# A change to a kernel

A Trainium2 kernel in Tile. Each change is traced through the code before it is run; then its result is given, and at the end why.

## The inputs

From the reference program:

~~~python
D_MODEL = 1024
BATCH = 1
SEQ = 256
DEPTH = 1
PLE_DIM = 256
MIX_WIDTH = D_MODEL
HG_WIDTH = D_MODEL // 2
HG_HEADS = 4
HG_DK = HG_WIDTH // HG_HEADS
HG_DV = HG_WIDTH // HG_HEADS
HG_CHUNK = 64
SB_WIDTH = MIX_WIDTH - HG_WIDTH
SB_HEADS = 8
SB_DH = SB_WIDTH // SB_HEADS
SB_BLOCK = 128
D_FF = -(-8 * D_MODEL // (3 * 256)) * 256
IN_COLS = 4 * HG_WIDTH + 3 * SB_WIDTH
EPS = 1e-6
D_MIX = D_MODEL
D_LRU = D_MIX // 2
LRU_HEADS = 8
LRU_HEAD_DIM = D_LRU // LRU_HEADS
CONV_WIDTH = 4
LRU_C = 8.0
D_GLA = D_MIX - D_LRU
GLA_HEADS = 4
GLA_DV = D_GLA // GLA_HEADS
GLA_DK = GLA_DV // 2
GLA_GATE_RANK = 16
GLA_GATE_NORM = 16.0
GLA_CHUNK = 64
N_GROUPS = 4
EXPERTS_PER_GROUP = 8
N_EXPERTS = N_GROUPS * EXPERTS_PER_GROUP
TOP_K = 2
D_EXPERT = D_MODEL // 2
MOE_BLOCK = 256
D_IN_PROJ = 2 * D_LRU + 2 * GLA_HEADS * GLA_DK + 2 * D_GLA + GLA_GATE_RANK
_drawn_inputs = setup_inputs
def setup_inputs(seed=0):
    out = dict(first_inputs(seed))
    for name, value in second_inputs(seed + 1).items():
        if name != "x":
            out[name + "_2"] = value
    return out
def setup_inputs(seed=0):
    import zlib
    import numpy as np
    out = dict(_drawn_inputs(seed))
    spreads = {}
    factors = {'conv_b_2': 3.393,
     'lru_br_2': 23.312,
     'lru_bi_2': 7.56,
     'gla_ba_2': 8.0,
     'b_coarse_2': 28.581,
     'b_fine_2': 8.0}
    for name, (base, spread) in spreads.items():
        noise = np.random.default_rng([zlib.crc32(name.encode()), seed]).standard_normal(out[name].shape)
        drawn = base * np.exp(spread * noise) if base else spread * noise
        out[name] = __import__('jax').numpy.asarray(drawn.astype(out[name].dtype))
    for name, factor in factors.items():
        out[name] = (out[name] * factor).astype(out[name].dtype)
    return out
~~~

## The kernel

This version passes the check below. Parts that the changes do not touch are left out, as marked.

~~~python
from contextlib import ExitStack
import concourse.bass as bass
import concourse.tile as tile
from concourse import mybir
from concourse._compat import with_exitstack
F32 = mybir.dt.float32
F32R = mybir.dt.float32r
BF16 = mybir.dt.bfloat16
I32 = mybir.dt.int32
AF = mybir.ActivationFunctionType
ALU = mybir.AluOpType
AX = mybir.AxisListType
PSUM = bass.MemoryType.PSUM
SP = mybir.EngineType.SP
P = 128
EPS = 1e-6
NEG = -1e30
# ... lines 18 to 24 stand in the diff
    dbg = dbg or (lambda name, ap: None)
    V, S, G, T = nc.vector, nc.scalar, nc.gpsimd, nc.tensor
    def pool(stack, name, bufs=1, **kw):
        return stack.enter_context(tc.tile_pool(name=name, bufs=bufs, reuse_waits="tile", **kw))
    const = pool(ctx, "const")
    res = pool(ctx, "res", 2)
    small = pool(ctx, "small", 4)
    ps = pool(ctx, "ps", 8, space=PSUM)
    dram = ctx.enter_context(tc.tile_pool(name="dram", bufs=1, space=bass.MemoryType.DRAM))
# ... lines 34 to 40 stand in the diff
        return f"{s}_{uid[0]}"
    def pst():
        return ps.tile([P, 512], F32, tag="ps", name=nm("ps"))
    def fl(t):
        return t.rearrange("p a t -> p (a t)")
    def kview(w):
        return w.rearrange("(j p) c -> p j c", p=P)
    raw_p = pool(st1, "wraw", 4)
    spl_p = pool(st1, "wspl", 2)
    w_in, w_ada = kview(d["w_in"][0]), kview(d["w_ada_2"][0])
    w_o, w_gu = kview(d["w_out"][0]), kview(d["w_gate_up"][0])
# ... lines 52 to 69 left out
    for i, sl in enumerate(SLABS):
# ... lines 71 to 90 left out
    def split(hi, lo, src, lo_eng=None):
# ... lines 92 to 94 left out
        lo_eng.tensor_tensor(lo, src, hi.bitcast(F32), op=ALU.subtract)
    def advance(n_load, n_split):
        while st["loaded"] < min(n_load, len(plan)):
            key, src, shape, _ = plan[st["loaded"]]
# ... lines 99 to 102 left out
        while st["split"] < min(n_split, len(plan)):
            key, src, shape, two = plan[st["split"]]
            if two:
                hi = spl_p.tile([P] + shape, F32R, tag="whi", name=nm("whi"))
                lo = spl_p.tile([P] + shape, F32R, tag="wlo", name=nm("wlo"))
# ... lines 108 to 117 left out
    x0 = res.tile([P, 2, 1024], F32, tag="res", name="x0")
    xin = d["x"][0].rearrange("(a p) f -> p a f", p=P)
    for a in range(2):
        nc.sync.dma_start(x0[:, a, :], xin[:, a, :])
    def bcast_row(src, pl=None, eng=None, n=1024):
# ... lines 123 to 129 stand in the diff
    G.memset(ones, 1.0)
    G.affine_select(out=ident, in_=ones, compare_op=ALU.is_equal, fill=0.0, base=0,
                    pattern=[[-1, P]], channel_multiplier=1)
    sel4 = big.tile([P, 8, 32], F32, name="sel4", bufs=1)
# ... lines 134 to 136 left out
    vec = const.tile([64, P], F32, name="vec")
# ... lines 138 to 151 left out
    for name, src, n in vsrc:
        nc.sync.dma_start(vec[r0:r0 + n, :], src)
        vcols[name] = (r0, n)
        r0 += n
    col = const.tile([P, 64], F32, name="col")
    def vcol(name, i=0, n=1):
        a = vcols[name][0] + i
        return col[:, a:a + n]
    def rsqrt_cols(ss, n, inv):
        m = small.tile([P, n], F32, tag=f"rm{n}", name=nm("rm"))
# ... lines 162 to 175 stand in the diff
            self.c = c
            self.ss = small.tile([P, 2, c], F32, tag=f"ssq{c}", name=nm("ssq"))
        def add(self, a, i, src, junk):
            S.activation(junk, src, AF.Square, accum_out=self.ss[:, a, i:i + 1])
        def rsqrt(self, n):
            s2 = self.ss[:, :, 0]
            if self.c > 1:
# ... lines 183 to 204 stand in the diff
        T.matmul(o, l[1], r[0], start=False, stop=stop)
    def fm_half(o, w, u, m):
        for j in range(8):
# ... lines 208 to 225 left out
    def weave(main, fill, every=1, count=1):
        for i, _ in enumerate(main):
            if i % every == every - 1:
                for _ in range(count):
                    next(fill, None)
# ... lines 231 to 242 stand in the diff
    oT_lo = op_.tile([P, 8, 256], F32R, name="oT_lo")
    mix_stack = ExitStack()
    mp = pool(mix_stack, "mix")
    mp2 = pool(mix_stack, "mix2", 2)
    it_t = mp.tile([P, P], I32, name="it_t")
    G.iota(it_t, [[1, P]], base=0, channel_multiplier=0)
    it_s = mp.tile([P, P], I32, name="it_s")
    G.iota(it_s, [[0, P]], base=0, channel_multiplier=1)
    xor = mp.tile([P, P], I32, name="xor")
    V.tensor_tensor(xor, it_t, it_s, op=ALU.bitwise_xor)
    G.affine_select(out=xor, in_=xor, compare_op=ALU.is_gt, fill=0, base=0,
                    pattern=[[1, P]], channel_multiplier=-1)
# ... lines 255 to 258 left out
        V.tensor_scalar(lmask[h], xor, float(h), None, op0=ALU.is_ge)
# ... lines 260 to 264 left out
    G.affine_select(out=negm, in_=negm, compare_op=ALU.is_gt, fill=NEG, base=0,
                    pattern=[[-1, P]], channel_multiplier=1)
# ... lines 267 to 301 left out
        S.activation(fl(KR[g]), pf, AF.Sigmoid, scale=-1.0)
# ... lines 303 to 311 left out
        V.tensor_tensor(fl(q0[g]), sq, pq, op=ALU.mult)
        V.tensor_tensor(fl(QD[g]), fl(q0[g]), fl(f[g]), op=ALU.mult)
# ... lines 314 to 330 left out
        for dst, i in ((sv, SV), (vi, HI)):
# ... lines 332 to 406 left out
        pc = pst()
# ... lines 408 to 427 left out
    scale = 64 ** -0.5
    sb_at = {}
    def sb_scores():
        for hp in range(4):
# ... lines 432 to 443 left out
                be = mp2.tile([P, 384], F32, tag="be", name=nm("be"))
# ... lines 445 to 454 left out
            for r in range(2):
                pt = pst()
# ... lines 457 to 462 left out
    def sb_out():
        for g in range(2):
# ... lines 465 to 477 left out
            for m in range(2):
                i = 2 * g + m
                src = o2[:, m * 256:(m + 1) * 256]
# ... lines 481 to 519 left out
    def mod_row(n, pl=None):
        i = mod_names.index(n)
        return bcast_row(mod_d[0, 1024 * i:1024 * i + 1024], pl)
# ... lines 523 to 536 left out
    s4 = small.tile([P, 4], F32, tag="s4", name="s4", bufs=1)
    V.tensor_reduce(s4, ssq.rearrange("p w a g -> p (w a) g"), axis=AX.X, op=ALU.add)
    rs4 = rsqrt_cols(s4, 4, 1.0 / 512)
# ... lines 540 to 546 stand in the diff
    mixt = mop.tile([P, 2, 1024], F32, name="mixt")
    ssm = SumSq(4)
    for cb in range(4):
        w = take("out", 256 * cb)
        top, bot = pst(), pst()
        tm_pair(top, w, (oT_hi, oT_lo), range(0, 4))
        tm_pair(bot, w, (oT_hi, oT_lo), range(4, 8))
        cs_ = slice(256 * cb, 256 * cb + 256)
        for a in range(2):
            dst = mixt[:, a, cs_]
            S.activation(dst, top[:, 256 * a:256 * a + 256], AF.Copy, scale=rs4[:, a:a + 1])
            V.scalar_tensor_tensor(dst, bot[:, 256 * a:256 * a + 256], rs4[:, 2 + a:3 + a], dst,
                                   op0=ALU.mult, op1=ALU.add)
            junk = mop2.tile([P, 256], F32, tag="jk", name=nm("jk"))
            ssm.add(a, cb, dst, junk)
        G.tensor_tensor(mixt[:, :, cs_], mixt[:, :, cs_], w_post[:, cs_].unsqueeze(1).to_broadcast([P, 2, 256]),
                        op=ALU.mult)
    modB = modulation(MOD_B)
    next(modB)
    next(modB)
# ... lines 567 to 585 stand in the diff
    hid_hi = fp.tile([P, 22, 256], F32R, name="hid_hi")
    hid_lo = fp.tile([P, 22, 256], F32R, name="hid_lo")
    def gate_up(i):
        pg = pst()
        fm_pair(pg, take("gu", 256 * i), uT)
        pu = pst()
        fm_pair(pu, take("gu", 2816 + 256 * i), uT)
        sl = fp2.tile([P, 512], F32, tag="sl", name=nm("sl"))
        S.activation(sl, pg, AF.Silu)
        V.tensor_tensor(sl, sl, pu, op=ALU.mult)
        split(fl(hid_hi[:, 2 * i:2 * i + 2, :]), fl(hid_lo[:, 2 * i:2 * i + 2, :]), sl)
# ... lines 597 to 599 left out
    for i, n in enumerate(("lru_wr_2", "lru_wi_2")):
        G.memset(bd[i], 0.0)
        src = d[n][0].rearrange("(a two) i j -> two i a j", two=2)
# ... lines 603 to 616 left out
    gmask = c2.tile([P, P], I32, name="gmask")
    G.memset(gmask, 1)
    G.affine_select(out=gmask, in_=gmask, compare_op=ALU.is_ge, fill=0, base=0,
                    pattern=[[1, P]], channel_multiplier=-1)
# ... lines 621 to 624 left out
    S.activation(lm[:, 0:4], lm[:, 0:4], AF.Exp, scale=-1.0)
    S.activation(lm[:, 0:4], lm[:, 0:4], AF.Ln, bias=1.0)
    V.tensor_scalar(lm[:, 4:8], lam, -1.0, 0.0, op0=ALU.mult, op1=ALU.max)
# ... lines 628 to 658 stand in the diff
    p_sb = fp.tile([P, 2, 256], F32, name="p_sb")
    nc.sync.dma_start(p_sb, d["p"][0, 0].rearrange("(a p) f -> p a f", p=P))
    acc = [[pst() for n in range(2)] for a in range(2)]
# ... lines 662 to 671 left out
    for a in range(2):
        for n in range(2):
            junk = fp2.tile([P, 512], F32, tag="sl", name=nm("jk"))
            ssy.add(a, n, acc[a][n], junk)
    pT = [fp.tile([P, 2, 256], F32R, name=f"pT{i}") for i in range(2)]
    pt = pst()
# ... lines 678 to 681 left out
    V.tensor_tensor(fl(pT[1]), pt, fl(pT[0]).bitcast(F32), op=ALU.subtract)
    rs = ssy.rsqrt(1024)
    h2 = res.tile([P, 2, 1024], F32, tag="res", name="h2")
    for a in range(2):
        for n in range(2):
            cs_ = slice(512 * n, 512 * n + 512)
# ... lines 688 to 692 left out
    pp1 = pool(ple, "ple", side="right")
    pp2 = pool(ple, "ple2", 2, side="right")
    pps = pp1.tile([P, 2, 1024], F32, name="pps")
    for a in range(2):
        for n in range(2):
            po = pst()
            for k in range(2):
                mm3(po, (pT[0][:, k, a * P:(a + 1) * P], pT[1][:, k, a * P:(a + 1) * P]),
                    (wpp[0][:, k, 512 * n:512 * n + 512], wpp[1][:, k, 512 * n:512 * n + 512]),
                    k == 0, k == 1)
            S.copy(pps[:, a, 512 * n:512 * n + 512], po)
    drain(modulation(MOD_C))
    hT = transposed(h2)
# ... lines 706 to 713 stand in the diff
        po = pst()
        tm_pair(po, w, hT)
        sgm = pp2.tile([P, 2, 256], F32, tag="sgm", name=nm("sgm"))
        S.activation(fl(sgm), po, AF.Sigmoid)
        cs_ = slice(256 * cb, 256 * cb + 256)
        V.tensor_tensor(sgm, sgm, pps[:, :, cs_], op=ALU.mult)
# ... lines 720 to 736 stand in the diff
    def load_expert(i, e, k):
        j = wsrc[k].shape[1] // P
        nc.sync.dma_start(W[3 * (i % 3) + k], wsrc[k][e].rearrange("o (p j) f -> p (o j f)", j=j))
    def open_w(n):
        wp = pool(mo, nm("mw"), side="right")
        for i in range(len(W), len(W) + n):
            W.append(wp.tile([P, 4096], F32, name=f"mw{i}"))
            if i < 3 * N_STATIC:
                load_expert(i // 3, slice(i // 3, i // 3 + 1), i % 3)
    mts = ExitStack()
# ... lines 747 to 753 stand in the diff
    gp = pool(gla, "gla")
    pl = pst()
    for a in range(2):
        for j in range(8):
            mm3(pl[:, 16 * a:16 * a + 16], (uT[0][:, j, a * P:(a + 1) * P], uT[1][:, j, a * P:(a + 1) * P]),
                (wlh[:, j, :], wll[:, j, :]), j == 0, j == 7)
    glt = gp.tile([P, 32], F32, name="glt")
    V.tensor_copy(glt, pl[:, :32])
    pl = pst()
    for a in range(2):
        T.transpose(pl[0:16, a * P:(a + 1) * P], glt[:, 16 * a:16 * a + 16], ident)
# ... lines 765 to 777 left out
    S.activation(fl(la), fl(la), AF.Exp, scale=-1.0)
    S.activation(fl(la), fl(la), AF.Ln, bias=1.0)
    V.tensor_tensor(fl(mn), fl(mn), fl(la), op=ALU.subtract)
    bcum = la
    V.tensor_tensor_scan(fl(bcum), rst_gl, fl(mn), 0.0, op0=ALU.mult, op1=ALU.add)
# ... lines 783 to 788 left out
    S.activation(fl(eb), fl(bcum), AF.Exp, scale=1.0 / 16)
    S.activation(fl(enb), fl(bcum), AF.Exp, scale=-1.0 / 16)
    S.activation(fl(ebl), fl(ebl), AF.Exp, scale=1.0 / 16)
    eb4 = fl(eb).rearrange("p (c i) -> p c i", i=64)
    kneg, kdec = enb, ebl
    V.tensor_tensor(fl(kneg), pk, fl(enb), op=ALU.mult)
    V.tensor_tensor(fl(kdec), pk, fl(ebl), op=ALU.mult)
# ... lines 796 to 802 left out
    for g in range(2):
        px = pst()
# ... lines 805 to 815 left out
    def slabs2():
        for g in range(2):
            pv = pst()
# ... lines 819 to 823 left out
        for g in range(2):
# ... lines 825 to 829 left out
            for a in range(2):
                dst = sgo[:, a, 256 * g:256 * g + 256]
# ... lines 832 to 863 left out
    def lru_gate(w, dst, bn):
        for g in range(2):
            pr = pst()
# ... lines 867 to 870 left out
    def mixers2():
        yield
        pt = pst()
# ... lines 874 to 883 left out
        G.tensor_tensor(fl(ig), fl(ig), fl(xc), op=ALU.mult)
# ... lines 885 to 888 left out
        for c in range(3):
# ... lines 890 to 897 left out
            for r in range(2):
                rr, cr = slice(64 * r, 64 * r + 64), slice(r * P, (r + 1) * P)
# ... lines 900 to 905 left out
        G.tensor_tensor(fl(rg), fl(av), fl(av), op=ALU.mult)
        yield
        V.scalar_tensor_tensor(fl(tv_), fl(rg), 1.0, fl(tv_), op0=ALU.add, op1=ALU.mult)
# ... lines 909 to 911 left out
        for a in range(2):
            po = pst()
# ... lines 914 to 923 left out
            for hh in range(4):
                junk = gp.tile([P, P], F32, tag="junk", name=nm("junk"))
                S.activation(junk, po[:, hh * P:(hh + 1) * P], AF.Square,
                             accum_out=ss8[:, 4 * a + hh:4 * a + hh + 1])
            og_ps.append(po)
            yield
        G.tensor_tensor(fl(tv_), fl(tv_), fl(ig), op=ALU.mult)
        G.memset(av[:, :, 0:1], 0.0)
        V.tensor_tensor_scan(fl(ig), fl(av), fl(tv_), 0.0, op0=ALU.mult, op1=ALU.add)
# ... lines 933 to 945 left out
    for j in range(0, 4, 2):
        pt = pst()
        for k in range(2):
            for a in range(2):
                T.transpose(pt[:, k * 256 + a * P:k * 256 + (a + 1) * P],
                            sgo[:, a, (j + k) * P:(j + k + 1) * P], ident)
        hi_ = fl(mT_hi[:, 4 + j:6 + j, :])
        S.copy(hi_, pt)
        V.tensor_tensor(fl(mT_lo[:, 4 + j:6 + j, :]), pt, hi_.bitcast(F32), op=ALU.subtract)
# ... lines 955 to 957 left out
    gla.close()
    lru.close()
    advance(len(plan), 0)
    open_w(3)
    xs = ExitStack()
# ... lines 963 to 970 stand in the diff
        tm_pair(po, w, (mT_hi, mT_lo))
        cs_ = slice(256 * cb, 256 * cb + 256)
# ... lines 973 to 1205 stand in the diff
        S.activation(xg.rearrange("p j s -> p (j s)"), x3[:, a], AF.Square, accum_out=ssf)
        rs = rsqrt_cols(ssf, 1, 1.0 / 1024)
        V.scalar_tensor_tensor(x3[:, a], x3[:, a], rs, rowF, op0=ALU.mult, op1=ALU.mult)
        nc.sync.dma_start(out[0].rearrange("(a p) f -> p a f", p=P)[:, a, :], x3[:, a])
    mo.close()
_INS = [
    "x", "p", "attn_pre_norm", "w_in", "hg_lower_gamma", "hg_out_norm", "sb_out_norm", "w_out",
    "attn_post_norm", "ffn_pre_norm", "w_gate_up", "w_down", "ffn_post_norm", "ple_proj",
    "ple_gate", "c_2", "w_ada_2", "b_ada_2", "g_mix_2", "g_ffn_2", "g_final_2", "w_in_2",
    "conv_w_2", "conv_b_2", "lru_wr_2", "lru_br_2", "lru_wi_2", "lru_bi_2", "lru_lambda_2",
    "gla_wa2_2", "gla_ba_2", "gla_gnorm_2", "w_out_2", "w_coarse_2", "b_coarse_2", "w_fine_2",
# ... lines 1217 to 1234 left out
~~~

## The check

Each version is built for the chip and then run in the instruction-level simulator with its race detector on. The run must end, and the outputs must be finite and agree with the reference within bounds. A version can fail by a data race, a semaphore race, a deadlock, NaN or inf, wrong values, a read of memory that it has not written, or a refusal by the build. The simulator fills memory that was never written with NaN and refuses most reads of bytes that still belong to an earlier tile. Tile gives a tile its slot at its first write; tiles of one tag take their slots in the order in which the code first writes them, while other ready work may be reordered; a deadlock over slots is found when the kernel is built. The race detector takes semaphore waits and drains, with what follows from them, as order. Queue order serves between TensorE's matmuls and transposes, except in the row-tile case below; on another engine it does not order a compute instruction's write after an earlier compute instruction's read, whatever the distance. It also counts as data races, when nothing orders them, two engines on one PSUM bank and 32-partition quadrant, reads included; two matmuls from different row tiles of one tiling mode into one bank and quadrant; and two Pool instructions in which different Q7 cores both read or both write the same 16 partitions, the cores being counted from each operand's start partition. A wait on an engine's compute instruction covers its earlier compute instructions. Most reads of SBUF or PSUM bytes last written under another tensor's name are refused, padding included.

## Change 1, to the kernel above

~~~diff
--- before.py
+++ after.py
@@ -18,7 +18,7 @@
 N_EXP = 32
 MAXPOS = 40
 N_STATIC = 3
-MIN_PAIRS = 5
+MINPOS = 8
 @with_exitstack
 def blocks_kernel(ctx: ExitStack, tc: tile.TileContext, d, out, dbg=None):
     nc = tc.nc
@@ -34,7 +34,7 @@
     mod_d = dram.tile([1, 6144], F32, name="mod_d")
     st1 = ctx.enter_context(ExitStack())
     big = pool(st1, "big", 2)
-    rows = pool(st1, "rows", 3)
+    rows = pool(st1, "rows", 2)
     uid = [0]
     def nm(s):
         uid[0] += 1
@@ -123,7 +123,9 @@
         t = (pl or rows).tile([P, n], F32, tag="row" if pl is None else nm("rowt"), name=nm("row"))
         (eng or nc.sync).dma_start(t, src.partition_broadcast(P))
         return t
-    w_pre = bcast_row(d["attn_pre_norm"][0])
+    npre = const.tile([16, P], F32, name="npre")
+    for i, n in enumerate(("attn_pre_norm", "ffn_pre_norm")):
+        nc.sync.dma_start(npre[8 * i:8 * i + 8, :], d[n][0].rearrange("(a p) -> a p", p=P))
     advance(3, 0)
     ident = const.tile([P, P], F32, name="ident")
     ones = const.tile([P, P], F32, name="ones")
@@ -162,14 +164,20 @@
         V.tensor_scalar(m, ss, inv, EPS, op0=ALU.mult, op1=ALU.add)
         ti = small.tile([P, n], I32, tag=f"ri{n}", name=nm("ri"))
         V.tensor_scalar(ti, m.bitcast(I32), 1, None, op0=ALU.logical_shift_right)
+        mh = small.tile([P, n], F32, tag=f"rh{n}", name=nm("rh"))
+        V.tensor_scalar(mh, m, -0.5, None, op0=ALU.mult)
         y = small.tile([P, n], F32, tag=f"ry{n}", name=nm("ry"))
         V.tensor_scalar(y.bitcast(I32), ti, -1.0, float(0x5F3759DF), op0=ALU.mult, op1=ALU.add)
         t = small.tile([P, n], F32, tag=f"rt{n}", name=nm("rt"))
         for _ in range(3):
-            V.tensor_tensor(t, y, y, op=ALU.mult)
-            V.tensor_tensor(t, t, m, op=ALU.mult)
-            V.tensor_scalar(t, t, -0.5, 1.5, op0=ALU.mult, op1=ALU.add)
-            V.tensor_tensor(y, y, t, op=ALU.mult)
+            if n <= 2:
+                for i in range(n):
+                    c = slice(i, i + 1)
+                    V.scalar_tensor_tensor(t[:, c], y[:, c], mh[:, c], y[:, c], op0=ALU.mult, op1=ALU.mult)
+            else:
+                V.tensor_tensor(t, y, y, op=ALU.mult)
+                V.tensor_tensor(t, t, mh, op=ALU.mult)
+            V.scalar_tensor_tensor(y, t, 1.5, y, op0=ALU.add, op1=ALU.mult)
         return y
     class SumSq:
         def __init__(self, c):
@@ -183,22 +191,42 @@
                 s2 = small.tile([P, 2], F32, tag="ss2", name=nm("ss2"))
                 V.tensor_reduce(s2, self.ss, axis=AX.X, op=ALU.add)
             return rsqrt_cols(s2, 2, 1.0 / n)
-    def transposed(src):
+    def transposed(src, fac=None, off=None, pl=None):
         hi = big.tile([P, 8, 256], F32R, tag="uTh", name=nm("uTh"), bufs=1)
         lo = big.tile([P, 8, 256], F32R, tag="uTl", name=nm("uTl"), bufs=1)
-        for j in range(0, 8, 2):
-            pt = pst()
+        pts = [pst() for j in range(4)]
+        for a in range(2):
+            for j in range(8):
+                T.transpose(pts[j // 2][:, j % 2 * 256 + a * P:j % 2 * 256 + (a + 1) * P],
+                            src[:, a, j * P:(j + 1) * P], ident)
+        for j, pt in zip(range(0, 8, 2), pts):
+            if fac is None:
+                h = fl(hi[:, j:j + 2, :])
+                S.copy(h, pt)
+                V.tensor_tensor(fl(lo[:, j:j + 2, :]), pt, h.bitcast(F32), op=ALU.subtract)
+                continue
             for k in range(2):
-                for a in range(2):
-                    T.transpose(pt[:, k * 256 + a * P:k * 256 + (a + 1) * P],
-                                src[:, a, (j + k) * P:(j + k + 1) * P], ident)
-            h = fl(hi[:, j:j + 2, :])
-            S.copy(h, pt)
-            V.tensor_tensor(fl(lo[:, j:j + 2, :]), pt, h.bitcast(F32), op=ALU.subtract)
+                i, p_ = j + k, pt[:, k * 256:(k + 1) * 256]
+                if off is None:
+                    S.activation(hi[:, i, :], p_, AF.Copy, scale=fac[:, i:i + 1])
+                    V.scalar_tensor_tensor(lo[:, i, :], p_, fac[:, i:i + 1], hi[:, i, :].bitcast(F32),
+                                           op0=ALU.mult, op1=ALU.subtract)
+                else:
+                    S.activation(hi[:, i, :], p_, AF.Identity, scale=fac[:, i:i + 1], bias=off[:, i:i + 1])
+                    t = pl.tile([P, 256], F32, tag="aff", name=nm("aff"), bufs=2)
+                    V.tensor_scalar(t, p_, fac[:, i:i + 1], off[:, i:i + 1], op0=ALU.mult, op1=ALU.add)
+                    V.tensor_tensor(lo[:, i, :], t, hi[:, i, :].bitcast(F32), op=ALU.subtract)
         return hi, lo
+    def columns(rows_, name, pl=const):
+        n = rows_.shape[0]
+        pt = pst()
+        T.transpose(pt[:, :n], rows_, ident[:n, :n])
+        c = pl.tile([P, n], F32, name=name)
+        V.tensor_copy(c, pt[:, :n])
+        return c
     def scaled(u, src, rs):
-        V.tensor_scalar(u[:, 0, :], src[:, 0, :], rs[:, 0:1], None, op0=ALU.mult)
-        S.activation(u[:, 1, :], src[:, 1, :], AF.Copy, scale=rs[:, 1:2])
+        V.tensor_scalar(u[:, 0, :], src[:, 0, :], rs[0], None, op0=ALU.mult)
+        S.activation(u[:, 1, :], src[:, 1, :], AF.Copy, scale=rs[1])
     def mm3(o, l, r, start, stop):
         T.matmul(o, l[0], r[0], start=start, stop=False)
         T.matmul(o, l[0], r[1], start=False, stop=False)
@@ -231,12 +259,13 @@
     ssx = SumSq(1)
     with tc.tile_pool(name="n0", bufs=1, reuse_waits="tile") as n0:
         u = n0.tile([P, 2, 1024], F32, name="u0")
-        xw = n0.tile([P, 2, 1024], F32, name="xw0")
+        rs = []
         for a in range(2):
             ssx.add(a, 0, x0[:, a, :], u[:, a, :])
-            V.tensor_tensor(xw[:, a, :], x0[:, a, :], w_pre, op=ALU.mult)
-        scaled(u, xw, ssx.rsqrt(1024))
-        uT = transposed(u)
+            rs.append(rsqrt_cols(ssx.ss[:, a, :], 1, 1.0 / 1024))
+        npc = columns(npre, "npc")
+        scaled(u, x0, rs)
+        uT = transposed(u, npc[:, 0:8])
     o_stack = ExitStack()
     op_ = pool(o_stack, "op")
     oT_hi = op_.tile([P, 8, 256], F32R, name="oT_hi")
@@ -540,7 +569,6 @@
     dbg("oT", oT_hi.bitcast(F32))
     mix_stack.close()
     w_post = bcast_row(d["attn_post_norm"][0])
-    w_fpre = bcast_row(d["ffn_pre_norm"][0])
     mo = ExitStack()
     mop = pool(mo, "mo")
     mop2 = pool(mo, "mo2", 2)
@@ -567,19 +595,21 @@
     rs = ssm.rsqrt(1024)
     h1 = res.tile([P, 2, 1024], F32, tag="res", name="h1")
     ssh = SumSq(1)
-    hw = mop.tile([P, 2, 1024], F32, name="hw")
+    us = mop.tile([P, 2, 1024], F32, name="us")
+    rs2 = []
     for a in range(2):
         V.scalar_tensor_tensor(h1[:, a, :], mixt[:, a, :], rs[:, a:a + 1], x0[:, a, :],
                                op0=ALU.mult, op1=ALU.add)
         ssh.add(a, 0, h1[:, a, :], mixt[:, a, :])
-        (V if a else G).tensor_tensor(hw[:, a, :], h1[:, a, :], w_fpre, op=ALU.mult)
+        rs2.append(rsqrt_cols(ssh.ss[:, a, :], 1, 1.0 / 1024))
     drain(modB)
-    scaled(hw, hw, ssh.rsqrt(1024))
-    uT = transposed(hw)
+    scaled(us, h1, rs2)
+    uT = transposed(us, npc[:, 8:16])
     dbg("h1", h1)
     mo.close()
     o_stack.close()
     c2 = pool(st1, "c2")
+    late = pool(ctx, "late", side="right")
     ffn = ExitStack()
     fp = pool(ffn, "ffn")
     fp2 = pool(ffn, "ffn2", 2)
@@ -628,31 +658,29 @@
     V.tensor_tensor(lm[:, 0:4], lm[:, 0:4], lm[:, 4:8], op=ALU.add)
     V.tensor_scalar(lm[:, 4:8], lm[:, 0:4], 8.0, None, op0=ALU.mult)
     V.tensor_scalar(lm[:, 8:12], lm[:, 0:4], -8.0, None, op0=ALU.mult)
-    wr = const.tile([P, 8, 36], F32, name="wr")
+    wr = late.tile([P, 8, 40], F32, name="wr")
+    G.memset(wr[:, :, 4:8], 0.0)
     nc.sync.dma_start(wr[:, :, 0:4], kview(d["w_coarse_2"][0]))
-    nc.sync.dma_start(wr[:, :, 4:36], kview(d["w_fine_2"][0]))
-    br = const.tile([1, 36], F32, name="br")
+    nc.sync.dma_start(wr[:, :, 8:40], kview(d["w_fine_2"][0]))
+    br = late.tile([1, 40], F32, name="br")
+    G.memset(br, NEG)
     nc.sync.dma_start(br[:, 0:4], d["b_coarse_2"])
-    nc.sync.dma_start(br[:, 4:36], d["b_fine_2"])
-    sut = const.tile([P, P], F32, name="sut")
+    nc.sync.dma_start(br[:, 8:40], d["b_fine_2"])
+    sut = late.tile([P, P], F32, name="sut")
     G.affine_select(out=sut, in_=ones, compare_op=ALU.is_gt, fill=0.0, base=0,
                     pattern=[[1, P]], channel_multiplier=-1)
-    iot = const.tile([P, P], F32, name="iot")
+    iot = late.tile([P, P], F32, name="iot")
     G.iota(iot, [[1, P]], base=0, channel_multiplier=0, allow_small_or_imprecise_dtypes=True)
-    desc = const.tile([P, 36], F32, name="desc")
-    G.iota(desc[:, 0:32], [[-1, 32]], base=32, channel_multiplier=0, allow_small_or_imprecise_dtypes=True)
-    G.iota(desc[:, 32:36], [[-1, 4]], base=4, channel_multiplier=0, allow_small_or_imprecise_dtypes=True)
-    qx = const.tile([P, 4], F32, name="qx")
+    qx = late.tile([P, 4], F32, name="qx")
     for r in range(4):
         G.memset(qx[32 * r:32 * r + 32, 0:1], 64.0 * r)
         G.iota(qx[32 * r:32 * r + 32, 1:2], [[0, 1]], base=0, channel_multiplier=1,
                allow_small_or_imprecise_dtypes=True)
     G.memset(qx[0:N_STATIC, 0:1], -1.0)
-    evm = const.tile([P, P], F32, name="evm")
+    evm = late.tile([P, P], F32, name="evm")
     V.tensor_copy(evm, qx[:, 1:2].to_broadcast([P, P]))
-    NP = MAXPOS // 2
-    off = const.tile([P, NP], F32, name="off")
-    G.iota(off, [[P, NP]], base=0, channel_multiplier=0, allow_small_or_imprecise_dtypes=True)
+    off = late.tile([P, MAXPOS // 2], F32, name="off")
+    G.iota(off, [[P, MAXPOS // 2]], base=0, channel_multiplier=0, allow_small_or_imprecise_dtypes=True)
     for i in range(3, 11):
         gate_up(i)
     w_fpost = bcast_row(d["ffn_post_norm"][0])
@@ -706,8 +734,10 @@
     ffn.close()
     dbg("h2", h2)
     x2 = res.tile([P, 2, 1024], F32, tag="res", name="x2")
-    xA = pp1.tile([P, 2, 1024], F32, name="xA")
-    rowA, rowB = mod_row("A1"), mod_row("B1")
+    us = pp1.tile([P, 2, 1024], F32, name="us2")
+    ab = small.tile([16, P], F32, tag="ab", name="ab1", bufs=1)
+    nc.sync.dma_start(ab, mod_d[0, 0:2048].rearrange("(a p) -> a p", p=P))
+    ab1 = columns(ab, "ab1c", pp1)
     ss2 = SumSq(4)
     for cb in range(4):
         w = take("pg", 256 * cb)
@@ -720,17 +750,13 @@
         V.tensor_tensor(x2[:, :, cs_], sgm, h2[:, :, cs_], op=ALU.add)
         for a in range(2):
             ss2.add(a, cb, x2[:, a, cs_], sgm[:, a, :])
-        G.tensor_tensor(xA[:, :, cs_], x2[:, :, cs_], rowA[:, cs_].unsqueeze(1).to_broadcast([P, 2, 256]),
-                        op=ALU.mult)
     dbg("x2", x2)
     modD = modulation(MOD_D)
     next(modD)
     rs = ss2.rsqrt(1024)
-    for a in range(2):
-        V.scalar_tensor_tensor(xA[:, a, :], xA[:, a, :], rs[:, a:a + 1], rowB, op0=ALU.mult, op1=ALU.add)
+    scaled(us, x2, [rs[:, a:a + 1] for a in range(2)])
     drain(modD)
-    dbg("hin", xA)
-    uT = transposed(xA)
+    uT = transposed(us, ab1[:, 8:16], ab1[:, 0:8], pp2)
     ple.close()
     W, wsrc = [], [d["w_gate_2"][0], d["w_up_2"][0], d["w_down_2"][0]]
     mo = ExitStack()
@@ -747,7 +773,20 @@
     mtp = pool(mts, "mt")
     mT_hi = mtp.tile([P, 8, 256], F32R, name="mT_hi")
     mT_lo = mtp.tile([P, 8, 256], F32R, name="mT_lo")
-    rowG1, rowA2, rowB2 = mod_row("G1"), mod_row("A2"), mod_row("B2")
+    rowG1 = mod_row("G1")
+    ab = small.tile([16, P], F32, tag="ab", name="ab2", bufs=1)
+    nc.sync.dma_start(ab, mod_d[0, 3072:5120].rearrange("(a p) -> a p", p=P))
+    ab2 = columns(ab, "ab2c", mtp)
+    abp = late.tile([P, 2, 8], F32, name="abp")
+    nc.sync.dma_start(abp, mod_d[0, 3072:5120].rearrange("(r p j) -> p r j", r=2, j=8))
+    wA = mtp.tile([P, 8, 40], F32, name="wA")
+    V.tensor_tensor(wA, wr, ab2[:, 8:16].unsqueeze(2).to_broadcast([P, 8, 40]), op=ALU.mult)
+    cB = late.tile([P, 40], F32, name="cB")
+    pc = pst()
+    for j in range(8):
+        T.matmul(pc[:, :40], ab2[:, j:j + 1].to_broadcast([P, P]), wr[:, j, :], start=j == 0, stop=False)
+    T.matmul(pc[:, :40], ones[0:1, :], br, start=False, stop=True)
+    V.tensor_copy(cB, pc[:, :40])
     lru = ExitStack()
     lp = pool(lru, "lru")
     gla = ExitStack()
@@ -963,8 +1002,19 @@
     xsp = pool(xs, "xs")
     xsp2 = pool(xs, "xs2", 2)
     x3 = res.tile([P, 2, 1024], F32, tag="res", name="x3")
-    xA = xsp.tile([P, 2, 1024], F32, name="xA2")
     ss3 = SumSq(4)
+    plg = pst()
+    def logits(cb):
+        pt = pst()
+        for k in range(2):
+            j = 2 * cb + k
+            for a in range(2):
+                T.transpose(pt[:, k * 256 + a * P:k * 256 + (a + 1) * P], x3[:, a, j * P:(j + 1) * P], ident)
+        xT = xsp2.tile([P, 2, 256], F32, tag="xT", name=nm("xT"))
+        S.copy(fl(xT), pt)
+        for k in range(2):
+            j = 2 * cb + k
+            T.matmul(plg[:40, :256], wA[:, j, :], xT[:, k, :], start=j == 0, stop=j == 7)
     for cb in range(4):
         w = take("out2", 256 * cb)
         po = pst()
@@ -973,233 +1023,229 @@
         V.tensor_tensor(x3[:, :, cs_], po.rearrange("p (a c) -> p a c", a=2),
                         rowG1[:, cs_].unsqueeze(1).to_broadcast([P, 2, 256]), op=ALU.mult)
         V.tensor_tensor(x3[:, :, cs_], x3[:, :, cs_], x2[:, :, cs_], op=ALU.add)
+        if cb:
+            logits(cb - 1)
         for a in range(2):
             junk = xsp2.tile([P, 256], F32, tag="jk", name=nm("jk"))
             ss3.add(a, cb, x3[:, a, cs_], junk)
-        G.tensor_tensor(xA[:, :, cs_], x3[:, :, cs_], rowA2[:, cs_].unsqueeze(1).to_broadcast([P, 2, 256]),
-                        op=ALU.mult)
+    logits(3)
     dbg("x3", x3)
-    rs = ss3.rsqrt(1024)
-    h2m = res.tile([P, 2, 1024], F32, tag="res", name="h2m")
-    for a in range(2):
-        V.scalar_tensor_tensor(h2m[:, a, :], xA[:, a, :], rs[:, a:a + 1], rowB2, op0=ALU.mult, op1=ALU.add)
-    dbg("h2m", h2m)
+    rs3 = ss3.rsqrt(1024)
+    lT = xsp.tile([40, 256], F32, name="lT")
+    V.tensor_copy(lT, plg[:40, :256])
+    pl = pst()
+    for a in range(2):
+        T.transpose(pl[:, 40 * a:40 * a + 40], lT[:, a * P:(a + 1) * P], ident[:40, :40])
+    L = late.tile([P, 2, 40], F32, name="L")
+    for a in range(2):
+        V.scalar_tensor_tensor(L[:, a], pl[:, 40 * a:40 * a + 40], rs3[:, a:a + 1], cB, op0=ALU.mult, op1=ALU.add)
+    dbg("L", L)
     xs.close()
     mts.close()
     st1.close()
     open_w(9 - len(W))
     mp = pool(mo, "moe")
-    hhi = mp.tile([P, 2, 8, P], F32R, name="hhi")
-    hlo = mp.tile([P, 2, 8, P], F32R, name="hlo")
+    xp3 = res.tile([P, 2, 8, P], F32, tag="res", name="xp3")
+    for a in range(2):
+        S.copy(xp3[:, a], x3[:, a, :].rearrange("t (p j) -> t j p", j=8))
     rowG2 = mod_row("G2", mp)
+    rowF = bcast_row(d["g_final_2"], mp)
     rk = ExitStack()
-    rp = pool(rk, "router")
-    h2T = rp.tile([P, 8, 256], F32, name="h2T")
-    for j in range(0, 8, 2):
-        pt = pst()
+    rp = pool(rk, "router", side="right")
+    def top(src, n, name):
+        mx = rp.tile([P, 2, 8], F32, name=name + "m")
+        ix = rp.tile([P, 2, 8], mybir.dt.uint32, name=name + "i")
+        for a in range(2):
+            V.max(mx[:, a], src[:, a])
+        for a in range(2):
+            V.max_index(ix[:, a], mx[:, a], src[:, a])
+        fx = rp.tile([P, 2, n], F32, name=name + "f")
+        V.tensor_copy(fx, ix[:, :, 0:n])
+        return mx, fx
+    cm, cf = top(L[:, :, 0:8], 1, "c")
+    fm = rp.tile([P, 2, 32], F32, name="fm")
+    pen = rp.tile([P, 2, 4], F32, name="pen")
+    for a in range(2):
+        V.tensor_scalar(pen[:, a], iot[:, 0:4], cf[:, a, :], NEG, op0=ALU.not_equal, op1=ALU.mult)
+    V.tensor_tensor(fm.rearrange("p a (g e) -> p (a g) e", g=4), L[:, :, 8:40].rearrange("p a (g e) -> p a g e", g=4),
+                    pen.unsqueeze(3).to_broadcast([P, 2, 4, 8]), op=ALU.add)
+    fmx, ef = top(fm, 2, "f")
+    M4 = rp.tile([P, 2, 4, 32], F32, name="M4")
+    M = M4[:, :, 0, :]
+    O1 = rp.tile([P, 2, 32], F32, name="O1")
+    for a in range(2):
+        V.tensor_scalar(O1[:, a], iot[:, 0:32], ef[:, a, 0:1], None, op0=ALU.is_equal)
+        V.scalar_tensor_tensor(M4[:, a], iot[:, 0:32].unsqueeze(1).to_broadcast([P, 4, 32]), ef[:, a, 1:2],
+                               O1[:, a].unsqueeze(1).to_broadcast([P, 4, 32]), op0=ALU.is_equal, op1=ALU.add)
+    pr_ = pst()
+    pc = pst()
+    for a in range(2):
+        T.matmul(pc[:, 0:2], M4[:, a].rearrange("p r e -> p (r e)"), ones[:, 0:2], start=a == 0, stop=a == 1)
+    T.matmul(pr_[:, 0:32], sut, M[:, 0, :], start=True, stop=True)
+    T.matmul(pr_[:, 32:64], ones, M[:, 0, :], start=True, stop=False)
+    T.matmul(pr_[:, 32:64], sut, M[:, 1, :], start=False, stop=True)
+    act = rp.tile([P, 2], F32, name="act")
+    V.tensor_tensor(act, pc[:, 0:2], qx[:, 0:1].to_broadcast([P, 2]), op=ALU.is_gt)
+    pp_ = pst()
+    actb = act[:, 0:1].to_broadcast([P, P])
+    T.matmul(pp_[:, 0:P], actb, sut, start=True, stop=True)
+    T.matmul(pp_[:, P:P + 2], actb, ones[:, 0:2], start=True, stop=True)
+    T.matmul(pp_[:, P + 2:P + 4], sut, act, start=True, stop=True)
+    rank = rp.tile([P, 2, 2], F32, name="rank")
+    junk = rp.tile([P, P], F32, name="rjunk")
+    for a in range(2):
         for k in range(2):
+            V.scalar_tensor_tensor(junk[:, 0:32], iot[:, 0:32], ef[:, a, k:k + 1], pr_[:, 32 * a:32 * a + 32],
+                                   op0=ALU.is_equal, op1=ALU.mult, accum_out=rank[:, a, k:k + 1])
+    rnd = rp.tile([P, 2, 2], F32, name="rnd")
+    V.tensor_scalar(rnd, rank, 64.0, None, op0=ALU.is_ge)
+    for r in (128.0, 192.0):
+        V.scalar_tensor_tensor(rnd, rank, r, rnd, op0=ALU.is_ge, op1=ALU.add)
+    qk = rp.tile([P, 2, 2], F32, name="qk")
+    V.scalar_tensor_tensor(qk, rnd, 32.0, ef, op0=ALU.mult, op1=ALU.add)
+    V.scalar_tensor_tensor(rank, rnd, -64.0, rank, op0=ALU.mult, op1=ALU.add)
+    posk = rp.tile([P, 2, 2], F32, name="posk")
+    for a in range(2):
+        for k in range(2):
+            V.scalar_tensor_tensor(junk, iot, qk[:, a, k:k + 1], pp_[:, 0:P],
+                                   op0=ALU.is_equal, op1=ALU.mult, accum_out=posk[:, a, k:k + 1])
+    dst = mp.tile([P, 2, 2], F32, name="dst")
+    V.scalar_tensor_tensor(dst, posk, 64.0, rank, op0=ALU.mult, op1=ALU.add)
+    dbg("dst", dst)
+    mq = pool(mo, "moe2", 2)
+    GT = mq.tile([P, 2, 256], F32, name="GT", bufs=1)
+    xg = mq.tile([P, 8, P], F32, name="xg", bufs=1)
+    Y = mq.tile([P, 1024], F32, name="Y", bufs=1)
+    Gr = mq.tile([P, 2, P], F32, name="Gr", bufs=1)
+    Gws = [mq.tile([P, 2, 3 * 64], F32, name=f"Gw{i}", bufs=1) for i in range(2)]
+    wt = mp.tile([P, 2, 2], F32, name="wt")
+    dsh = mp.tile([P, 4, MAXPOS // 2], F32, name="dsh")
+    rsg = mp.tile([P, 2], F32, name="rsg")
+    V.tensor_copy(rsg, rs3)
+    def one_hot(out_, t, a, p_, w):
+        s_ = [dsh[:, 2 * a + k, p_:p_ + 1] if p_ else dst[:, a, k:k + 1] for k in range(2)]
+        V.tensor_scalar(out_, iot, s_[0], w(0), op0=ALU.is_equal, op1=ALU.mult)
+        V.tensor_scalar(t, iot, s_[1], w(1), op0=ALU.is_equal, op1=ALU.mult)
+        V.tensor_tensor(out_, out_, t, op=ALU.add)
+    def slots(p_):
+        for a in range(2):
+            t = mq.tile([P, P], F32, tag="g1", name=nm("g1"))
+            one_hot(Gr[:, a], t, a, p_, lambda k: rsg[:, a:a + 1])
+    def weights(p_):
+        Gw = Gws[p_ % 2]
+        for a in range(2):
+            t = mq.tile([P, P], F32, tag="g1", name=nm("g1"))
+            one_hot(Gw[:, a, 0:P], t, a, p_, lambda k: wt[:, a, k:k + 1])
+            S.copy(Gw[:, a, 128:192], Gw[:, a, 0:64])
+    def gather(jh):
+        px = pst()
+        for jj in range(4):
             for a in range(2):
-                T.transpose(pt[:, k * 256 + a * P:k * 256 + (a + 1) * P],
-                            h2m[:, a, (j + k) * P:(j + k + 1) * P], ident)
-        S.copy(fl(h2T[:, j:j + 2, :]), pt)
-    for a in range(2):
-        hv = h2m[:, a, :].rearrange("t (p j) -> t j p", j=8)
-        S.copy(hhi[:, a], hv)
-        V.tensor_tensor(hlo[:, a], hv, hhi[:, a].bitcast(F32), op=ALU.subtract)
-    pl = pst()
-    for a in range(2):
-        o = pl[:, 36 * a:36 * a + 36]
-        for j in range(8):
-            T.matmul(o, h2T[:, j, a * P:(a + 1) * P], wr[:, j, :], start=j == 0, stop=False)
-        T.matmul(o, ones[0:1, :], br, start=False, stop=True)
-    L = rp.tile([P, 2, 36], F32, name="L")
-    V.tensor_copy(L.rearrange("p a c -> p (a c)"), pl[:, 0:72])
-    dbg("L", L)
-    def bc(t, n):
-        return t.unsqueeze(2).to_broadcast([P, 2, n])
-    def first_max(src, n, dcol, name):
-        m = rp.tile([P, 2], F32, name=name + "m")
-        V.tensor_reduce(m, src, axis=AX.X, op=ALU.max)
-        oh = rp.tile([P, 2, n], F32, name=name + "oh")
-        V.tensor_tensor(oh, src, bc(m, n), op=ALU.is_equal)
-        V.tensor_tensor(oh, oh, desc[:, dcol:dcol + n].unsqueeze(1).to_broadcast([P, 2, n]), op=ALU.mult)
-        k = rp.tile([P, 2], F32, name=name + "k")
-        V.tensor_reduce(k, oh, axis=AX.X, op=ALU.max)
-        V.tensor_tensor(oh, oh, bc(k, n), op=ALU.is_equal)
-        return m, oh
-    cl = L[:, :, 0:4]
-    cm, cg = first_max(cl, 4, 32, "c")
+                T.matmul(px[:, jj * P:(jj + 1) * P], xp3[:, a, 4 * jh + jj, :], Gr[:, a], start=a == 0, stop=a == 1)
+        for jj in range(4):
+            j = 4 * jh + jj
+            S.activation(xg[:, j, :], px[:, jj * P:(jj + 1) * P], AF.Identity,
+                         scale=abp[:, 1, j:j + 1], bias=abp[:, 0, j:j + 1])
+    slots(0)
+    gather(0)
+    gather(1)
+    prow = rp.tile([P, 4], F32, name="prow")
+    V.tensor_copy(prow, pp_[:, P:P + 4])
+    oh = rp.tile([P, MAXPOS], F32, name="oh")
+    V.tensor_scalar(oh, iot[:, 0:MAXPOS], prow[:, 2:3], act[:, 0:1], op0=ALU.is_equal, op1=ALU.mult)
+    pe = pst()
+    T.matmul(pe[:, 0:MAXPOS], evm, oh, start=True, stop=True)
+    ei = mp.tile([1, MAXPOS + 1], I32, name="ei")
+    V.tensor_copy(ei[:, 0:MAXPOS], pe[0:1, 0:MAXPOS])
+    V.tensor_copy(ei[:, MAXPOS:MAXPOS + 1], prow[0:1, 0:1])
+    dbg("ei", ei)
     ce = rp.tile([P, 2, 4], F32, name="ce")
-    V.tensor_tensor(ce, cl, bc(cm, 4), op=ALU.subtract)
+    V.tensor_tensor(ce, L[:, :, 0:4], cm[:, :, 0:1].to_broadcast([P, 2, 4]), op=ALU.subtract)
     S.activation(ce, ce, AF.Exp)
     pg_ = rp.tile([P, 2], F32, name="pg_")
     V.tensor_reduce(pg_, ce, axis=AX.X, op=ALU.add)
-    V.tensor_scalar(cg, cg, -1.0, -NEG, op0=ALU.add, op1=ALU.mult)
-    fm = rp.tile([P, 2, 32], F32, name="fm")
-    for a in range(2):
-        V.tensor_tensor(fm[:, a].rearrange("p (g e) -> p g e", g=4),
-                        L[:, a, 4:36].rearrange("p (g e) -> p g e", g=4),
-                        cg[:, a].unsqueeze(2).to_broadcast([P, 4, 8]), op=ALU.add)
-    m1, O1 = first_max(fm, 32, 0, "f1")
-    fm2 = rp.tile([P, 2, 32], F32, name="fm2")
-    V.scalar_tensor_tensor(fm2, O1, 3 * NEG, fm, op0=ALU.mult, op1=ALU.add)
-    m2, O2 = first_max(fm2, 32, 0, "f2")
-    wt = mp.tile([P, 2, 2], F32, name="wt")
     e2 = rp.tile([P, 2], F32, name="e2")
-    V.tensor_tensor(e2, m2, m1, op=ALU.subtract)
+    V.tensor_tensor(e2, fmx[:, :, 1], fmx[:, :, 0], op=ALU.subtract)
     S.activation(e2, e2, AF.Exp)
     dn = rp.tile([P, 2], F32, name="dn")
     V.scalar_tensor_tensor(dn, e2, 1.0, pg_, op0=ALU.add, op1=ALU.mult)
     V.reciprocal(wt[:, :, 0], dn)
     V.tensor_tensor(wt[:, :, 1], wt[:, :, 0], e2, op=ALU.mult)
-    M = rp.tile([P, 2, 32], F32, name="M")
-    V.tensor_tensor(M, O1, O2, op=ALU.add)
-    pr_ = pst()
-    T.matmul(pr_[:, 0:32], sut, M[:, 0, :], start=True, stop=True)
-    T.matmul(pr_[:, 32:64], ones, M[:, 0, :], start=True, stop=False)
-    T.matmul(pr_[:, 32:64], sut, M[:, 1, :], start=False, stop=True)
-    M4 = rp.tile([P, 2, 4, 32], F32, name="M4")
-    for a in range(2):
-        V.tensor_copy(M4[:, a], M[:, a].unsqueeze(1).to_broadcast([P, 4, 32]))
-    pc = pst()
-    for a in range(2):
-        T.matmul(pc[:, 0:2], M4[:, a].rearrange("p r e -> p (r e)"), ones[:, 0:2], start=a == 0, stop=a == 1)
-    act = rp.tile([P, 2], F32, name="act")
-    V.tensor_tensor(act, pc[:, 0:2], qx[:, 0:1].to_broadcast([P, 2]), op=ALU.is_gt)
-    actb = rp.tile([P, P], F32, name="actb")
-    V.tensor_copy(actb, act[:, 0:1].to_broadcast([P, P]))
-    pp_ = pst()
-    T.matmul(pp_[:, 0:P], actb, sut, start=True, stop=True)
-    T.matmul(pp_[:, P:P + 2], actb, ones[:, 0:2], start=True, stop=True)
-    T.matmul(pp_[:, P + 2:P + 4], sut, act, start=True, stop=True)
-    prow = rp.tile([P, P + 4], F32, name="prow")
-    V.tensor_copy(prow, pp_[:, 0:P + 4])
-    oh = rp.tile([P, MAXPOS], F32, name="oh")
-    V.tensor_scalar(oh, iot[:, 0:MAXPOS], prow[:, P + 2:P + 3], act[:, 0:1], op0=ALU.is_equal, op1=ALU.mult)
-    pe = pst()
-    T.matmul(pe[:, 0:MAXPOS], evm, oh, start=True, stop=True)
-    ei = mp.tile([1, MAXPOS + 1], I32, name="ei")
-    V.tensor_copy(ei[:, 0:MAXPOS], pe[0:1, 0:MAXPOS])
-    V.tensor_copy(ei[:, MAXPOS:MAXPOS + 1], prow[0:1, P:P + 1])
-    dbg("ei", ei)
-    Q = rp.tile([P, 4, 32], F32, name="Q")
-    for r in range(4):
-        V.tensor_scalar(Q[:, r, :], prow[:, 32 * r:32 * r + 32], -1.0 * r, 64.0, op0=ALU.add, op1=ALU.mult)
-    Qd = rp.tile([P, 3, 32], F32, name="Qd")
-    V.tensor_tensor(Qd, Q[:, 1:4, :], Q[:, 0:3, :], op=ALU.subtract)
-    rank = rp.tile([P, 2, 32], F32, name="rank")
-    V.tensor_copy(rank.rearrange("p a e -> p (a e)"), pr_[:, 0:64])
-    D = rp.tile([P, 2, 32], F32, name="D")
-    V.tensor_tensor(D, rank, Q[:, 0:1, :].to_broadcast([P, 2, 32]), op=ALU.add)
-    tmp = rp.tile([P, 2, 32], F32, name="tmp")
-    for r in range(1, 4):
-        for a in range(2):
-            V.scalar_tensor_tensor(tmp[:, a], rank[:, a], 64.0 * r, Qd[:, r - 1, :],
-                                   op0=ALU.is_ge, op1=ALU.mult)
-        V.tensor_tensor(D, D, tmp, op=ALU.add)
-    dst = rp.tile([P, 2, 2], F32, name="dst")
-    for k, O in enumerate((O1, O2)):
-        V.tensor_tensor(tmp, O, D, op=ALU.mult)
-        V.tensor_reduce(dst[:, :, k], tmp, axis=AX.X, op=ALU.add)
-    dbg("dst", dst)
     dbg("wt", wt)
-    dsh = mp.tile([P, 4, NP], F32, name="dsh")
+    weights(0)
     for i in range(4):
         V.tensor_scalar(dsh[:, i, :], off, -1.0, dst[:, i // 2, i % 2:i % 2 + 1], op0=ALU.mult, op1=ALU.add)
-    rk.close()
     npos = nc.values_load(ei[0:1, MAXPOS:MAXPOS + 1], min_val=N_STATIC, max_val=MAXPOS)
-    mq = pool(mo, "moe2", 2)
-    yr = res.tile([P, 2, 1024], F32, tag="res", name="yr")
-    Y, rowF = yr[:, 0], yr[:, 1]
-    nc.sync.dma_start(rowF, d["g_final_2"].partition_broadcast(P))
     def load_pos(i):
         e = nc.values_load(ei[0:1, i:i + 1], engines=[SP], min_val=0, max_val=N_EXP - 1)
         for k in range(3):
             load_expert(i, bass.ds(e, 1), k)
-    GT = mq.tile([P, 256], F32, name="GT", bufs=1)
-    xg = mq.tile([P, 8, P], F32, name="xg", bufs=1)
-    Gws = [mq.tile([P, 2, P], F32, name=f"Gw{i}", bufs=1) for i in range(2)]
-    def one_hots(pr):
-        Gw = Gws[pr % 2]
-        Gu = mq.tile([P, 2, P], F32R, tag="Gu", name=nm("Gu"), bufs=1)
-        g1 = mq.tile([P, P], F32, tag="g1", name=nm("g1"), bufs=1)
-        for a in range(2):
-            V.tensor_scalar(Gw[:, a], iot, dsh[:, 2 * a, pr:pr + 1], wt[:, a, 0:1],
-                            op0=ALU.is_equal, op1=ALU.mult)
-            V.tensor_scalar(g1, iot, dsh[:, 2 * a + 1, pr:pr + 1], wt[:, a, 1:2],
-                            op0=ALU.is_equal, op1=ALU.mult)
-            V.tensor_tensor(Gw[:, a], Gw[:, a], g1, op=ALU.add)
-            V.tensor_scalar(Gu[:, a], Gw[:, a], 0.0, None, op0=ALU.is_gt)
-        return Gu
-    def gather(Gu):
-        for jh in range(2):
-            px = pst()
-            for jj in range(4):
-                j = 4 * jh + jj
-                o = px[:, jj * P:(jj + 1) * P]
-                for a in range(2):
-                    T.matmul(o, hhi[:, a, j, :], Gu[:, a], start=a == 0, stop=False)
-                    T.matmul(o, hlo[:, a, j, :], Gu[:, a], start=False, stop=a == 1)
-            S.copy(xg[:, 4 * jh:4 * jh + 4, :].rearrange("p j s -> p (j s)"), px)
-    def scatter():
-        for a in range(2):
-            for n in range(2):
-                po = pst()
-                T.matmul(po, GT[:, a * P:(a + 1) * P], Y[:, 512 * n:512 * n + 512], start=True, stop=True)
-                dst_ = x3[:, a, 512 * n:512 * n + 512]
-                V.tensor_tensor(dst_, dst_, po, op=ALU.add)
-    def pair(pr):
-        wg, wu, wd = ([W[3 * ((2 * pr + r) % 3) + k] for r in range(2)] for k in range(3))
-        ph = []
-        for w in (wg, wu):
-            po = pst()
-            for j in range(8):
-                for r in range(2):
-                    T.matmul(po[64 * r:64 * r + 64, :], xg[:, j, 64 * r:64 * r + 64],
-                             w[r][:, 512 * j:512 * j + 512], start=j == 0, stop=j == 7)
-            ph.append(po)
-        Gu = one_hots(pr + 1) if pr + 1 < NP else None
-        hd = mq.tile([P, 512], F32, tag="hd", name=nm("hd"), bufs=1)
-        S.activation(hd, ph[0], AF.Silu)
-        V.tensor_tensor(hd, hd, ph[1], op=ALU.mult)
-        if pr:
-            scatter()
-        pt = pst()
-        Gw = Gws[pr % 2]
-        for a in range(2):
-            T.transpose(pt[:, a * P:(a + 1) * P], Gw[:, a], ident)
-        S.copy(GT, pt[:, :256])
-        hT_ = mq.tile([P, 4, P], F32, tag="hT_", name=nm("hT_"), bufs=1)
-        pt = pst()
-        hv = hd.rearrange("s (p j) -> s j p", j=4)
-        for j in range(4):
-            T.transpose(pt[:, j * P:(j + 1) * P], hv[:, j, :], ident)
-        S.copy(hT_.rearrange("p j s -> p (j s)"), pt)
-        if Gu is not None:
-            gather(Gu)
+    def scatter(a):
         for n in range(2):
             po = pst()
-            for j in range(4):
-                for r in range(2):
-                    T.matmul(po[64 * r:64 * r + 64, :], hT_[:, j, 64 * r:64 * r + 64],
-                             wd[r][:, 1024 * j + 512 * n:1024 * j + 512 * n + 512],
-                             start=j == 0, stop=j == 3)
-            cs_ = slice(512 * n, 512 * n + 512)
-            V.tensor_tensor(Y[:, cs_], po, rowG2[:, cs_], op=ALU.mult)
-        with ExitStack() as es:
-            for i in (2 * pr + 3, 2 * pr + 4):
-                if i < MAXPOS:
-                    if i >= 2 * MIN_PAIRS:
-                        es.enter_context(tc.If(npos > i))
-                    load_pos(i)
-    gather(one_hots(0))
-    for pr in range(MIN_PAIRS):
-        pair(pr)
+            T.matmul(po, GT[:, n, a * P:(a + 1) * P], Y[:, 512 * n:512 * n + 512], start=True, stop=True)
+            dst_ = x3[:, a, 512 * n:512 * n + 512]
+            V.tensor_tensor(dst_, dst_, po, op=ALU.add)
+    def position(i):
+        wg, wu, wd = (W[3 * (i % 3) + k] for k in range(3))
+        sl = slice(64 * (i % 2), 64 * (i % 2) + 64)
+        po = pst()
+        for j in range(8):
+            for r, w in enumerate((wg, wu)):
+                T.matmul(po[64 * r:64 * r + 64, :], xg[:, j, sl], w[:, 512 * j:512 * j + 512],
+                         start=j == 0, stop=j == 7)
+        if i % 2 == 0 and i + 2 < MAXPOS:
+            slots(i // 2 + 1)
+            weights(i // 2 + 1)
+        gu = mq.tile([P, 4, P], F32, tag="gu", name=nm("gu"), bufs=1)
+        gv, pv = gu.rearrange("s j p -> s p j"), po.rearrange("s (p j) -> s p j", j=4)
+        S.activation(gv[0:64], pv[0:64], AF.Silu)
+        V.tensor_copy(gv[64:128], pv[64:128])
+        def between(half):
+            if i % 2 == 0:
+                if i:
+                    scatter(half)
+            elif i + 1 < MAXPOS:
+                gather(half)
+        between(0)
+        pt = pst()
+        for j in range(4):
+            T.transpose(pt[:, j * P:(j + 1) * P], gu[:, j, :], ident)
+        hT_ = mq.tile([P, 4, P], F32, tag="hT_", name=nm("hT_"), bufs=1)
+        pt = pt.rearrange("p (j s) -> p j s", j=4)
+        S.copy(hT_, pt)
+        V.tensor_tensor(hT_[:, :, 0:64], hT_[:, :, 0:64], hT_[:, :, 64:128], op=ALU.mult)
+        between(1)
+        po = pst()
+        for j in range(4):
+            for h in range(2):
+                n = h ^ (i % 2)
+                T.matmul(po[64 * h:64 * h + 64, :], hT_[:, j, 0:64],
+                         wd[:, 1024 * j + 512 * n:1024 * j + 512 * n + 512], start=j == 0, stop=j == 3)
+        if i % 2 == 0:
+            pt = pst()
+            Gw = Gws[i // 2 % 2]
+            for a in range(2):
+                T.transpose(pt[:, a * P:(a + 1) * P], Gw[:, a, 0:128], ident)
+                T.transpose(pt[:, 256 + a * P:256 + (a + 1) * P], Gw[:, a, 64:192], ident)
+            S.copy(GT.rearrange("p n t -> p (n t)"), pt)
+        for h in range(2):
+            rr, cs_ = slice(64 * h, 64 * h + 64), slice(512 * (h ^ (i % 2)), 512 * (h ^ (i % 2)) + 512)
+            V.tensor_tensor(Y[rr, cs_], po[rr, :], rowG2[rr, cs_], op=ALU.mult)
+        if i + 3 < MAXPOS:
+            with ExitStack() as es:
+                if i + 3 >= MINPOS:
+                    es.enter_context(tc.If(npos > i + 3))
+                load_pos(i + 3)
+    rk.close()
+    for i in range(MINPOS):
+        position(i)
     with ExitStack() as ifs:
-        for pr in range(MIN_PAIRS, NP):
-            ifs.enter_context(tc.If(npos > 2 * pr))
-            pair(pr)
-    scatter()
+        for i in range(MINPOS, MAXPOS):
+            ifs.enter_context(tc.If(npos > i))
+            position(i)
+    scatter(0)
+    scatter(1)
     dbg("y", x3)
     for a in range(2):
         ssf = small.tile([P, 1], F32, tag="ssf", name=nm("ssf"))
~~~

### Trace

1. Hunks in order.
- `MINPOS = 8` replaces `MIN_PAIRS`; `rows` goes from 3 to 2 slots.
- `npre` [16,128] replaces `w_pre` and `w_fpre`; `rsqrt_cols` gains `mh`.
- `transposed` holds four `ps` tiles at once and takes `fac`, `off`; `columns` is new.
- Both pre-norms move behind the transposes through `npc`.
- New right-side pool `late`; `wr`, `br` widen to 40 columns.
- `ab`, `ab1`, `ab2`, `abp`, `wA`, `cB` replace the rows A1, B1, A2, B2.
- `logits` accumulates in `plg`; `L` is [128,2,40].
- The router uses `V.max`, `V.max_index`; `xp3` takes a `res` slot.
- `position(i)` replaces `pair(pr)`, with `Y`, `GT`, `Gr`, `Gws` in `mq`.

2. Slots. Tag "row" users printed: `w_post`, `w_fpost`, `rowG1`, each read in its own phase. `rowG2` and `rowF` go to `mp` under unique tags. Two slots suffice for these. Tag "res" (2 slots) runs x0, h1, h2, x2, x3, xp3. `xp3` needs x2's slot; x2's last printed read is `V.tensor_tensor(x3[...], x3[...], x2[...], op=ALU.add)`, before `xp3` is written. Tag "ab" (1 slot): the second load follows the transpose inside `columns(ab, "ab1c", pp1)`. In the `out2` loop `plg`, `po` and `pt` take 3 of 8 banks. In the router `pr_`, `pc`, `pp_`, two `px`, `pe` make 6.

3. `rsqrt_cols`: t = y·mh·y = −0.5·m·y², then y = (t+1.5)·y, the Newton step as before. With four live `small` slots per tag, both entries of `rs` survive until `scaled`.

4. `transposed`: bank j//2 gets columns `j % 2 * 256 + a * P`, so 0, 128, 256, 384 are each written once. After the transpose the partition is feature j·128+p; `npc[p, i]` is norm[i·128+p] from `"(a p) -> a p"`. The layouts agree. For the affine branch, hi is ScalarE's fma rounded to F32R and lo = t − hi, so the sum equals t. ScalarE and VectorE both read `pt`; one tile, and Tile serialises same-bank pairs of two engines.

5. Is `ab1[:, 8:16]` the factor and `ab1[:, 0:8]` the offset? That needs B1 at 0:1024, A1 at 1024:2048, B2 at 3072, A2 at 4096. `mod_names` is left out; `abp[:, 1]` as scale follows the same order. `abp` is "(r p j)" with feature p·8+j, matching `xp3` from `"t (p j) -> t j p"` and `load_expert`'s `"(p j) f"`.

6. Pool nesting. Right side: `late` opens first, then `pp1`/`pp2` (closed), the `mw` pools, then `rp`, closed by `rk.close()` before `mo.close()`. `mq` opens on the left after `rp`. Each side closes in reverse order. After `rk.close()`, `position` uses `dsh`, `wt`, `rsg`, `rowG2`, `ei` from `mp` and `iot`, `abp` from `late`; nothing from `rp`. Space in the last phase: 9×16 KiB for `W`, 16 for `res`, 8 for rows, about 23 for `mq`, about 4 for `rp`, under 5 for `late` and constants, near 200 KiB. `hhi`, `hlo` (16 KiB) and `h2T` are gone, so the total falls.

7. Logits. logits = rs·(x3·(A2⊙wr)) + (B2·wr + br). `wA`, `plg`, `cB` give these terms; `plg[:40, :256]` starts at j=0 and stops at j=7 across four calls, with the transposes in other banks. Columns 4:8: `wr` is zeroed, `br` holds NEG from `G.memset(br, NEG)`, so `L[:, :, 4:8]` is about −1e30, finite, and pads the coarse max to 8 inputs. `cf` lies in 0..3. `pen` is NEG off-group. `V.tensor_tensor(fm...)` pairs a [P,8,8] output with [P,2,4,8] inputs; counts and order are equal (64), and whether the builder demands equal rank the Trainium skill does not say.

8. Routing. `M4` = onehot(e2) + O1, four copies. In `pr_`, the second `start=True` clears the bank's bits, but group 0:32 is already complete and its data stays; group 32:64 overwrites, then adds. `rank` and `posk` read one PSUM tensor each, which is legal. `qk` = 32·rnd + e indexes `pp_[:, 0:P]`; `dst` = 64·pos + rank mod 64. Positions are bounded by 32 + 512/64 = 40 = MAXPOS. `prow[:, 2:3]` is `pp_` column P+2, as before. `slots(0)` uses `dst` since `p_` is 0, so `dsh` is first read in `position(0)`, after its write.

9. Position loop by hand.
- i=0: reads `xg[:, j, 0:64]`; `slots(1)`, `weights(1)` write `Gr`, `Gws[1]`; no scatter. `GT` comes from `Gws[0]`. h=0 writes `Y[0:64, 0:512]`, h=1 writes `Y[64:128, 512:1024]`.
- i=1: reads `xg[:, j, 64:128]`, then `gather` refills `xg` for pair 1. n = h^1 writes `Y[0:64, 512:1024]` and `Y[64:128, 0:512]`.
- i=2: `scatter(0)`, `scatter(1)` read all of `Y` and `GT` before both are rewritten; `weights(2)` overwrites `Gws[0]`, already consumed at i=0.
- Column half 0 has rows (pos0, pos1), matching `Gw[:, a, 0:128]`; half 1 has (pos1, pos0), matching `Gw[:, a, 64:192]` with 128:192 copied from 0:64. The mapping holds.
- i=38: 40 < 40 fails, no slots; i=39: no gather. `dsh` index peaks at 19.
- Operands: `pv[64:128]` goes to `gv[64:128]`; `rowG2[rr]` and `po[rr]` share start partitions; the h tiles are column tiles in different quadrants.

10. Weights. `load_pos(i + 3)` targets `W[3 * (i % 3) + k]`, the slot position i has just read. Positions 3..7 load unconditionally; from i=5 on, under `tc.If(npos > i + 3)`. Position 8 runs only if npos > 8, the same condition that loaded it. The old stacked `If` is gone with no wait lost. Unused `ei` entries are 0, in range.

11. Odd npos, e.g. 13: the last position is 12. The final scatter reads `Y` quarters left by position 11, finite and written under the name `Y`. Their `GT` rows belong to slots 64..127 of pair 6, which no `dst` matches, so the weight is 0. With even npos both quarters are fresh. Could pair tiles written inside a skipped `If` be read later? `GT` is rewritten only by an even position that ran, and `x3` gets each pair once.

12. Weighing. No fault certain on every schedule was found. Open possibilities, by when they would be met: a build refusal of the stride-0 stationary operands (`ab2[:, j:j + 1].to_broadcast([P, P])`, `actb`) or the mixed-rank `fm` add; then the unseen order of `mod_names`. The riskiest new access is the final scatter's read of stale `Y` quarters, closed by the unconditional `for i in range(MINPOS): position(i)` and zero rows in `GT`. The version is expected to pass.

Verdict before the run: it passes the check (chance of passing: 66 in 100).

### Result

The version deadlocked.

~~~text
DeadlockException: Deadlock detected!
Tile fm_5450 (needed by I-5452, InstMax from kernel.py::1059) is waiting for a slot of tag 'fm' (without tag= or offset=, a tile's tag is its name) of pool 'router' (bufs=1); all of that tag's slots are held by fm_5445.
If the tiles on a line above must be live at the same time, raise bufs= for their tag or give some of them another tag.
  line 1277, in kernel: with tile.TileContext(nc) as tc:
~~~

## Why change 1 failed

Another version passed the same check. Against the failing version:

~~~diff
--- before.py
+++ after.py
@@ -1069,7 +1069,7 @@
         V.tensor_scalar(pen[:, a], iot[:, 0:4], cf[:, a, :], NEG, op0=ALU.not_equal, op1=ALU.mult)
     V.tensor_tensor(fm.rearrange("p a (g e) -> p (a g) e", g=4), L[:, :, 8:40].rearrange("p a (g e) -> p a g e", g=4),
                     pen.unsqueeze(3).to_broadcast([P, 2, 4, 8]), op=ALU.add)
-    fmx, ef = top(fm, 2, "f")
+    fmx, ef = top(fm, 2, "t")
     M4 = rp.tile([P, 2, 4, 32], F32, name="M4")
     M = M4[:, :, 0, :]
     O1 = rp.tile([P, 2, 32], F32, name="O1")
~~~

The rule comes from the message: without `tag=` or `offset=`, a tile's tag is its name. Pool `router` is opened by `pool(rk, "router", side="right")` with the helper's default `bufs=1`, so each name owns one slot.

`fm = rp.tile([P, 2, 32], F32, name="fm")` takes tag 'fm'. The call `top(fm, 2, "f")` allocates `mx` with `name=name + "m"`, which is "f" + "m" = "fm", the same tag. `V.max(mx[:, a], src[:, a])` reads `fm` and writes `mx`.

`mx` gets its slot at that first write. The only slot is held by `fm_5445`, which is released only after all its readers finish: this same max, the second max and both `V.max_index` calls. So I-5452 waits for a release that depends on itself. The build reports this at `with tile.TileContext(nc) as tc:`, before any simulation.

The earlier kernel used `first_max(fm, 32, 0, "f1")` and `"f2"`, giving "f1m" and "f2m", which never collided with "fm".

The repair `top(fm, 2, "t")` yields "tm", "ti" and "tf". None matches another printed `rp` name, so input and output get separate slots. This cures the fault. The failing version is never built, so it is never simulated: both tiles must be live within one instruction.

On a chip. The build stops while the instructions are being ordered, so no program exists and nothing reaches a chip.

The trace in hindsight. Step 2 counted tags "row", "res", "ab" and the banks, but no step listed the names that `top` builds in the one-slot `rp`. Step 1 said only "The router uses `V.max`, `V.max_index`", and step 8 began at `M4`. The trace assumed that untagged tiles with computed names get distinct slots. Expanding `name + "m"` for "c" and "f" gives "cm" and "fm". The second matches `name="fm"` six lines above the call, and that tile is the call's input.

Three terms of step 6's total are off. Its terms give 144 + 16 + 8 + 23 + 4 + 5 = 200 KiB, but by the printed tiles `mq` comes to 19 KiB (tag "g1" has two slots), `rp` to under 3, and `late` with the printed `const` tiles to about 6 rather than under 5, which makes about 196 for these terms, with pool `small` and the tiles left out of the print not counted. "The total falls" counted only removals and left out `Y` and `rowF` (8 KiB), which moved from `yr` into the MoE pools.

Step 12's doubts (stride-0 operands, the mixed-rank add, `mod_names` order) all stand unchanged in the passing version. That settles them for the simulator check only.

To carry over. When a change adds a helper that builds tile names by concatenation in a pool with `bufs=1` and no `tag=`, expand every name per call and compare it with the pool's other names, above all with the tile passed in as input.
